# A change to a kernel

A Trainium2 kernel in raw Bass. Each change is traced through the code before it is run; then its result is given, and at the end why.

## The inputs

From the reference program:

~~~python
D_MODEL = 1024
BATCH = 1
SEQ = 512
DEPTH = 2
N_META = 16
BLOCK_Q = 128
N_HEADS_SB = 8
N_HEADS_FOX = 8
HEAD_DIM = D_MODEL // (N_HEADS_SB + N_HEADS_FOX)
D_SB = N_HEADS_SB * HEAD_DIM
D_FOX = N_HEADS_FOX * HEAD_DIM
D_IN_ATTN = 3 * D_SB + 3 * D_FOX + N_HEADS_FOX
D_FF = 2816
POOL_WINDOWS = (2, 4, 8, 16)
N_POOL_GROUPS = len(POOL_WINDOWS)
POOL_GROUP = D_MODEL // N_POOL_GROUPS
RMS_EPS = 1e-6
N_EVEN = (DEPTH + 1) // 2
N_ODD = DEPTH // 2
kernel_name = "hybrid_stickbreak_fox_pool_macaron"
_drawn_inputs = setup_inputs
def setup_inputs(seed: int = 0) -> dict:
    key = jax.random.key(seed)
    ks = jax.random.split(key, 20)
    f32 = jnp.float32
    nrm = lambda k, shp, s: jax.random.normal(k, shp, f32) * s
    return {
        "x": nrm(ks[0], (BATCH, SEQ, D_MODEL), 1.0),
        "meta_tokens": nrm(ks[1], (N_META, D_MODEL), 1.0),
        "g_ffn1": 1.0 + nrm(ks[2], (DEPTH, D_MODEL), 0.02),
        "w_ffn1_in": nrm(ks[3], (DEPTH, D_MODEL, 2 * D_FF), D_MODEL ** -0.5),
        "w_ffn1_out": nrm(ks[4], (DEPTH, D_FF, D_MODEL), D_FF ** -0.5),
        "g_mix": 1.0 + nrm(ks[5], (DEPTH, D_MODEL), 0.02),
        "g_ffn2": 1.0 + nrm(ks[6], (DEPTH, D_MODEL), 0.02),
        "w_ffn2_in": nrm(ks[7], (DEPTH, D_MODEL, 2 * D_FF), D_MODEL ** -0.5),
        "w_ffn2_out": nrm(ks[8], (DEPTH, D_FF, D_MODEL), D_FF ** -0.5),
        "w_attn_in": nrm(ks[9], (N_EVEN, D_MODEL, D_IN_ATTN), D_MODEL ** -0.5),
        "b_forget": 2.0 + nrm(ks[10], (N_EVEN, N_HEADS_FOX), 0.1),
        "w_attn_out": nrm(ks[11], (N_EVEN, D_SB + D_FOX, D_MODEL), (D_SB + D_FOX) ** -0.5),
        "w_pool": nrm(ks[12], (N_ODD, N_POOL_GROUPS, POOL_GROUP, POOL_GROUP), POOL_GROUP ** -0.5),
        "pool_scale": 1.0 + nrm(ks[13], (N_ODD, D_MODEL), 0.02),
        "g_final": 1.0 + nrm(ks[14], (D_MODEL,), 0.02),
    }
def setup_inputs(seed=0):
    import zlib
    import numpy as np
    out = dict(_drawn_inputs(seed))
    spreads = {}
    factors = {'g_ffn1': 4.646,
     'g_mix': 3.177,
     'g_ffn2': 5.957,
     'b_forget': 49.592,
     'pool_scale': 18.685,
     'g_final': 8.22}
    for name, (base, spread) in spreads.items():
        noise = np.random.default_rng([zlib.crc32(name.encode()), seed]).standard_normal(out[name].shape)
        drawn = base * np.exp(spread * noise) if base else spread * noise
        out[name] = __import__('jax').numpy.asarray(drawn.astype(out[name].dtype))
    for name, factor in factors.items():
        out[name] = (out[name] * factor).astype(out[name].dtype)
    return out
~~~

## The kernel

This version passes the check below. Parts that the changes do not touch are left out, as marked.

~~~python
import concourse.bass as bass
from concourse import mybir
from contextlib import ExitStack
import numpy as np
F32 = mybir.dt.float32
F32R = mybir.dt.float32r
ACT = mybir.ActivationFunctionType
ALU = mybir.AluOpType
AXX = mybir.AxisListType.X
P = 128
D = 1024
DK = D // P
META = 16
SEQ = 512
T = META + SEQ
# ... lines 16 to 20 left out
QKV, QKV_PLAIN = 24, 4
# ... lines 22 to 26 left out
HD = 64
# ... lines 28 to 31 left out
RING = 4
UNIT = 8 * P
AHEAD = 2
QT = 5
MASKED = -3.0e38
BAND = P + max(WINDOWS) - 1
STEPS = 8
# ... lines 39 to 41 left out
        self.kind, self.n0, self.t0, self.x0, self.s0, self.xg0 = kind, n0, t0, x0, s0, xg0
        self.gain, self.which, self.layer, self.last, self.swapped = gain, which, layer, last, swapped
        self.late = n0 == 0 or last
        self.blocks = []
        self.pairs = []
# ... lines 47 to 50 left out
        self.s, self.n, self.t, self.f, self.head, self.role, self.f0 = s, n, t, f, head, role, f0
# ... lines 52 to 58 left out
def plan():
# ... lines 60 to 64 left out
    for at, (kind, which, layer, gain) in enumerate(order):
        ph = Phase(kind, n, t, x, s, xg, gain, which, layer, at == len(order) - 1, swapped)
        out.append(ph)
        if kind == "ffn":
            f, chain, begun = 0, [], 0
            def put(role, at_, f0, tile):
                nonlocal made, whole, outs, n
                p = Pair(made, n, tile, at_, len(chain), role, f0, whole, outs, rows)
                chain.append(p)
                made, n = made + 1, n + 2
                if role == "out":
                    outs += 1
                else:
                    whole += 1
                return p
# ... lines 80 to 116 left out
def trunk(nc, x, meta_tokens, g_ffn1, w_ffn1_in, w_ffn1_out, g_mix, g_ffn2, w_ffn2_in, w_ffn2_out,
# ... lines 118 to 122 left out
    with ctx:
        def sb(name, shape, dt=F32, at=ctx):
            return at.enter_context(nc.sbuf_tensor(name, shape, dt))
        def sem(name):
            return ctx.enter_context(nc.semaphore(name))
        h = sb("h", [P, DK, T])
        b0_hi = sb("b0_hi", [P, DK, T], F32R)
        b0_lo = sb("b0_lo", [P, DK, T], F32R)
        raw_all = sb("raw_all", [P, RING * UNIT])
        raw = [raw_all[:, i * UNIT:(i + 1) * UNIT] for i in range(RING)]
        w_hi = [sb(f"w_hi{i}", [P, UNIT], F32R) for i in range(RING)]
        w_lo = [sb(f"w_lo{i}", [P, UNIT], F32R) for i in range(RING)]
        norm = ExitStack()
        rinv = sb("rinv", [P, T], F32, norm)
        sumsq = sb("sumsq", [P, T], F32, norm)
        sq = sb("sq", [P, T], F32, norm)
        norm.close()
        norm = ExitStack()
# ... lines 141 to 147 stand in the diff
        neg_tri = sb("neg_tri", [P, P])
# ... lines 149 to 187 left out
        late = ExitStack()
# ... lines 189 to 192 left out
        v_tok = sb("v_tok", [P, 2, QT, SEQ], F32, late)
        head_v = [sb(f"head_v{i}", [P, 2, QT, P], F32, late) for i in range(2)]
        sb_kk, sb_qq, sb_ql, fx_qq, fx_kk, fx_qc, fx_kc = ([None, None] for _ in range(7))
        for e in (1, 0):
# ... lines 197 to 199 left out
            if e == 0:
                fg_only = ExitStack()
                fg_room = sb("fg_room", [NH, 4, T], F32, fg_only)
                fg_only.close()
            sb_qq[e] = sb(f"sb_qq{e}", [P, T], F32R, late)
            sb_ql[e] = sb(f"sb_ql{e}", [P, T], F32R, late)
# ... lines 206 to 212 stand in the diff
        qk_hi = [sb(f"qk_hi{i}", [P, T], F32R, late) for i in range(2)]
        qk_lo = [sb(f"qk_lo{i}", [P, T], F32R, late) for i in range(2)]
        c_room = sb("c_room", [P, 4 * T], F32R, late)
        first_probs = sb("first_probs", [P, META], F32, late)
        first_turned = sb("first_turned", [P, META], F32, late)
# ... lines 218 to 232 stand in the diff
        qk_dram = nc.dram_tensor("qk_dram", [2, 16, P, T], F32).ap()
        B = ((b0_hi, b0_lo), (b1_hi, b1_lo))
        psum = [ctx.enter_context(nc.psum_tensor(f"pair{i}", [P, 2, 512], F32)) for i in range(4)]
# ... lines 236 to 238 left out
        unit_done = sem("unit_done")
        drained = sem("drained")
# ... lines 241 to 293 left out
        p2_done = sem("p2_done")
        p5_done = sem("p5_done")
        p6_done = sem("p6_done")
        p7_done = sem("p7_done")
# ... lines 298 to 332 left out
        first_masked, first_max, first_exp, first_inv, first_p, first_zero, stick_tail = (sem(n) for n in (
            "first_masked first_max first_exp first_inv first_p first_zero stick_tail").split())
# ... lines 335 to 338 left out
        top_first_out = sem("top_first_out")
        top_second_out = sem("top_second_out")
# ... lines 341 to 345 left out
        tri_ready = sem("tri_ready")
        v_zero = sem("v_zero")
        sp_high = sem("sp_high")
# ... lines 349 to 365 left out
        def stick_cols(g):
            return stick_tile(g)[2] + (2 * META if g % 4 == 0 else 0)
        def z_psum(g):
            return psum[0][:, g % 2, :]
        def fox_tile(g):
            return META + (g % 4) * P, 2 * META + P - META + (g % 4) * P
        def probs_pad(s):
            return probs[s][:, META + (s + 1) * P:(s + 2) * P]
        def s_psum(g):
            return psum[1][:, 0, :] if g % 2 == 0 else psum[2][:, :, :].rearrange("p a b -> p (a b)")
        FIRST_S = 384
# ... lines 377 to 436 left out
        def count_ge(eng, sem_, count, apart=False):
            if isinstance(count, int) and count <= 0:
                return
            if apart:
                wait_apart(eng, sem_, count)
            else:
                eng.wait_ge(sem_, count)
        def steps(eng, step, drain):
            for g in range(STEPS):
                step(0, g, True)
            with eng.Fori(1, NH // 2) as hp:
# ... lines 448 to 459 stand in the diff
        def strip_of(u):
# ... lines 461 to 466 left out
        def v_turned_out(eng, r, copy):
            kind, jt = r // QT, r % QT
            _, kn = key_tile(jt)
            eng.wait_ge(vt_turned, r + 1)
            if jt == QT - 1:
                eng.wait_ge(v_pad, kind + 1)
            copy(v_tok[0:kn, kind, jt, :], v_bank(r)[0:kn, :]).then_inc(vt_odd if r % 2 else vt_even, 1)
# ... lines 474 to 480 stand in the diff
                    sp.dma_start(dst.bitcast(F32), src).then_inc(staged[e], 16)
                def part(v, tile):
                    return qk_dram[v, bass.ds(tile, 1), rows, :].rearrange("a p t -> (a p) t")
                put(sb_qq[e][0:HD, :], part(0, hp))
                put(sb_qq[e][HD:P, :], part(0, hp))
                put(sb_ql[e][0:HD, :], part(1, hp))
# ... lines 487 to 502 stand in the diff
                sp.wait_ge(qk_stored[i], 32 * 8)
            sp.wait_ge(c_stored, 16)
            sp.wait_ge(aug_ones, 3)
# ... lines 506 to 519 stand in the diff
                    stage_qk(hp, e)
                    sp.wait_ge(fx_pv, STEPS * (hp - 1) + 4 * (e + 1))
                    stage_v(hp, e)
# ... lines 523 to 527 left out
        def attn_pe(pe, ph, product, out_first, sums, pair, third, fourth, X, A):
            for j in range(QKV_PLAIN):
# ... lines 530 to 534 left out
                if j == 0:
                    sums(ph.s0, ph.x0, ph.n0, False)
                    pe.wait_ge(wf_split, 2)
                    for k in range(DK):
                        for w, v in ((wf_hi, 0), (wf_hi, 1), (wf_lo, 0)):
                            for e in range(2):
                                mm = nc.tensor.matmul(psum[2][0:NH, e, 0:HALF], w[:, k, :],
                                                      X[v][:, k, e * HALF:(e + 1) * HALF],
# ... lines 543 to 550 stand in the diff
                t0, kn = key_tile(jt)
                if r == 0 or r == QT:
                    done = last_p.head - 1 if r == 0 else last_p.head + 1
                    pe.wait_ge(top_first_out, done)
                    pe.wait_ge(top_second_out, done)
                    pe.wait_ge(bottom_out, done)
                if r == 2:
# ... lines 558 to 581 stand in the diff
                count_ge(pe, w_done, c - 1)
# ... lines 583 to 596 left out
            def fox_scores(hp, g):
                e, s, c = g // 4, g % 4, STEPS * hp + g
                q0, nk = fox_tile(g)
# ... lines 600 to 611 left out
            def sticks(hp, g):
                e, s, c = g // 4, g % 4, STEPS * hp + g
                k0, q0, nq = stick_tile(g)
# ... lines 615 to 627 left out
            def turn(hp, g):
                e, s, c = g // 4, g % 4, STEPS * hp + g
                q0, nk = fox_tile(g)
                pe.wait_ge(p_done, c + 1)
                if s == 0:
                    pe.wait_ge(first_exp, 2 * hp + e + 1)
                sc = s_psum(g)
                for b in range(s + 2):
                    cols = slice(b * P, (b + 1) * P)
                    mm = nc.tensor.transpose(sc[:, cols], probs[s][:, cols], ident[:, :])
                if s == 0:
                    pe.wait_ge(first_p, 2 * hp + e + 1)
                    mm = nc.tensor.transpose(sc[0:META, FIRST_T:FIRST_T + P], first_probs[:, :], ident[:, :])
                mm.then_inc(p_turned, 1)
            def stick_values(hp, g):
                e, s, c = g // 4, g % 4, STEPS * hp + g
                k0, q0, nq = stick_tile(g)
                w = weight[g % 2]
                if g == 0:
# ... lines 647 to 652 stand in the diff
                if s == 0:
                    nc.tensor.matmul(o_main[:, 0, SEQ - META:SEQ], head_v[e][:, 0, QT - 1, :], w[:, nq:nq + META],
# ... lines 655 to 658 left out
            def fox_values(hp, g):
# ... lines 660 to 663 left out
                q0, _ = fox_tile(g)
# ... lines 665 to 668 left out
                if s == 0:
                    mm = nc.tensor.matmul(o_first[:, 1, :], head_v[e][:, 1, 0, :], first_turned[:, :],
                                          start=False, stop=True, skip_group_check=True)
# ... lines 672 to 687 stand in the diff
                    fox_values(*v)
                if t is not None:
                    turn(*t)
# ... lines 691 to 693 left out
            def pe_drain():
# ... lines 695 to 697 left out
                turn(last, 7)
                fox_values(last, 5)
                stick_values(last, 6)
# ... lines 701 to 706 stand in the diff
            out_first(n1, X)
            for m in range(1, DK):
                product(n1 + m, m % RING, DK, X, False)
        def attn_act(act, ph, split, tail, root, a_high, s23_high, s14_high, a22_high, p1_copy, u2_copy, u4_copy, X, A):
            act.wait_ge(consts2, 2)
            nc.scalar.activation(tri_r[:, :], neg_tri[:, :], ACT.Copy).then_inc(tri_ready, 1)
            act.wait_ge(fg_landed, 32)
            nc.scalar.activation(wf_hi[:, :, :], wf_raw[:, :, :], ACT.Copy).then_inc(wf_split, 1)
            act.wait_ge(drained, ph.n0)
            for k in range(DK):
                kh, kk = k // KH, k % KH
                nc.scalar.activation(qkv_x[:, 2 * kh:2 * kh + 2, kk * HALF:(kk + 1) * HALF],
                                     h[:, k, :].rearrange("p (a b) -> p a b", a=2), ACT.Copy,
                                     scale=gains[:, ph.gain_mix * DK + k:ph.gain_mix * DK + k + 1]).then_inc(x_gained, 1)
# ... lines 721 to 731 left out
            def top_high(p):
                if p.f < QK:
                    act.wait_ge(top_first_out, p.head + 1)
                    act.wait_ge(top_second_out, p.head + 1)
                    qk_high(p.f)
            def bottom_high(p):
# ... lines 738 to 743 stand in the diff
            act.wait_ge(fg_step, 2)
            nc.scalar.activation(fg_abs, fg, ACT.Abs).then_inc(fg_act, 1)
            act.wait_ge(fg_act, 1)
            nc.scalar.activation(fg_abs, fg_abs, ACT.Exp, scale=-1.0).then_inc(fg_act, 1)
            act.wait_ge(fg_act, 2)
            nc.scalar.activation(fg_abs, fg_abs, ACT.Ln, bias=1.0).then_inc(fg_act, 1)
# ... lines 750 to 762 left out
            for p in ph.pairs:
# ... lines 764 to 770 stand in the diff
                    top_high(prev)
# ... lines 772 to 779 stand in the diff
                if prev is not None:
                    bottom_high(prev)
# ... lines 782 to 834 stand in the diff
                count_ge(act, sb_pv, c - 1)
                nc.scalar.activation(weight[g % 2][:, 0:stick_cols(g)], z_psum(g)[:, 0:stick_cols(g)],
                                     ACT.Exp).then_inc(w_done, 1)
            def o_upper(hp):
                wait_apart(act, fx_pv, STEPS * hp + STEPS)
                nc.scalar.activation(o_firsts(X[0], hp), o_first, ACT.Copy).then_inc(o_hi, 1)
                for kind in range(2):
                    nc.scalar.activation(o_tile(X[0], hp, kind), o_main[:, kind, :], ACT.Copy).then_inc(o_hi, 1)
# ... lines 843 to 855 left out
        def attn_dve(dve, ph, split, tail, inverse, clear_sums, weight_sums_13, weight_sum_2, weight_sum_4, a_low, a22_low,
# ... lines 857 to 895 left out
            def c12_out(p):
                dve.wait_ge(unit_done, p.n + 1)
                room_free(p.f)
                cols = in_half(1, False)
                nc.vector.scalar_tensor_tensor(room_of(p.f)[:, cols], psum[0][:, p.q, 0:HALF], scale_of(p.f), rinv[:, cols],
                                               ALU.mult, ALU.mult).then_inc(top_second_out, 1)
            def c22_out(p):
                dve.wait_ge(p7_done, p.s + 1)
                dve.wait_ge(u4_out, p.s + 1)
                room_free(p.f + 1)
                nc.vector.tensor_tensor(room_of(p.f + 1)[:, in_half(1, False)], psum[2][:, p.q, 0:HALF],
                                        qkv_parts[:, U4_PART, :], ALU.subtract).then_inc(drained, 1)
            def c21_out(p):
                dve.wait_ge(unit_done, p.n + 2)
                dve.wait_ge(u2_out, p.s + 1)
                room_free(p.f + 1)
                nc.vector.tensor_tensor(room_of(p.f + 1)[:, in_half(0, False)], psum[2][:, p.q, 0:HALF],
                                        qkv_parts[:, U2[p.q], :], ALU.subtract).then_inc(drained, 1)
            def bottom_scaled(p):
                dve.wait_ge(drained, p.n + 2)
                o = room_of(p.f + 1)
                nc.vector.scalar_tensor_tensor(o, o, scale_of(p.f + 1), rinv[:, :], ALU.mult, ALU.mult).then_inc(bottom_out, 1)
# ... lines 918 to 948 left out
            for p in ph.pairs:
# ... lines 950 to 968 left out
                if prev is None:
# ... lines 970 to 984 stand in the diff
# ... lines 985 to 989 left out
                elif p.f == QK + 2:
# ... lines 991 to 1008 stand in the diff
                diag = sc[:, q0:q0 + P]
# ... lines 1010 to 1014 left out
                nc.vector.tensor_reduce(stats[:, g % 2, 0:1], sc[:, 0:nk], AXX, ALU.max, negate=True).then_inc(max_done, 1)
                if s == 0:
                    dve.wait_ge(first_masked, 2 * hp + e + 1)
                    nc.vector.tensor_reduce(stats[0:META, 2, 0:1], diag, AXX, ALU.max, negate=True).then_inc(first_max, 1)
                w = stick_cols(g)
# ... lines 1020 to 1028 stand in the diff
                    dve.wait_ge(sp_masked, c)
                    dve.wait_ge(stick_ready, c)
# ... lines 1031 to 1033 left out
                        dve.wait_ge(stick_tail, 2 * hp + e + 1)
# ... lines 1035 to 1042 stand in the diff
                dve.wait_ge(p_exp, c + 1)
                nc.vector.reciprocal(stats[:, g % 2, 2:3], stats[:, g % 2, 1:2]).then_inc(p_inv, 1)
                dve.wait_ge(p_inv, c + 1)
                p = probs[s][:, 0:nk]
                nc.vector.tensor_scalar(p, p, stats[:, g % 2, 2:3], None, ALU.mult).then_inc(p_done, 1)
                if s == 0:
                    dve.wait_ge(first_exp, 2 * hp + e + 1)
# ... lines 1050 to 1053 left out
            def fox_turned(hp, g):
                s, c = g % 4, STEPS * hp + g
                dve.wait_ge(p_turned, c + 1)
                count_ge(dve, fx_pv, c - 3)
                src = s_psum(g)
                if s == 0:
                    nc.vector.tensor_copy(first_turned[0:META, :], src[0:META, FIRST_T:FIRST_T + META])
                nc.vector.tensor_copy(turned_p[s][:, :, :],
                                      src[:, 0:(s + 2) * P].rearrange("p (b q) -> p b q", q=P)).then_inc(pt_out, 1)
            def o_lower(hp):
                dve.wait_ge(o_hi, 3 * hp + 1)
                nc.vector.tensor_tensor(o_firsts(X[1], hp), o_first, o_firsts(X[0], hp), ALU.subtract).then_inc(o_split, 1)
                for kind in range(2):
                    dve.wait_ge(o_hi, 3 * hp + kind + 2)
                    nc.vector.tensor_tensor(o_tile(X[1], hp, kind), o_main[:, kind, :], o_tile(X[0], hp, kind),
                                            ALU.subtract).then_inc(o_split, 1)
# ... lines 1070 to 1075 stand in the diff
            split(n1 + AHEAD, AHEAD)
# ... lines 1077 to 1097 left out
        def _(sp):
# ... lines 1099 to 1123 left out
            for ph in PHASES:
                if ph.kind == "ffn":
                    wi, wo = w_in[ph.which][ph.layer], w_out[ph.which][ph.layer]
                    for n0, t0, f0, nf, plain, pairs in ph.blocks:
                        for u in range(3 if n0 == 0 else 0, 2 * plain):
                            fetch_to(n0 + u, u % RING, DK, strip(wi, 0, DK, (f0 + u // 2) * P + (u % 2) * FF))
                        for p in pairs:
                            free = pairs[p.head - 2].n + 2 if p.head >= 2 else None
# ... lines 1132 to 1177 left out
            def split(n, j):
                if isinstance(n, int) and n >= UNITS:
                    return
                land_wait(act, n, j)
                if not isinstance(n, int) or n >= RING:
                    act.wait_ge(unit_done, n - RING + 1)
                nc.scalar.activation(w_hi[j][:, :], raw[j][:, :], ACT.Copy).then_inc(hi_ready, 1)
# ... lines 1185 to 1520 left out
            def split(n, j):
                if isinstance(n, int) and n >= UNITS:
                    return
                dve.wait_ge(hi_ready, n + 1)
                nc.vector.tensor_tensor(w_lo[j][:, :], raw[j][:, :], w_hi[j][:, :], ALU.subtract).then_inc(lo_ready, 1)
# ... lines 1526 to 2012 left out
        def _(pe):
# ... lines 2014 to 2104 left out
            def third_product(ph, A, p):
                pe.wait_ge(u4_out, p.s + 1)
                pe.wait_ge(s14_lo, p.s + 1)
                seventh(psum[0][:, p.q, 0:width(ph.last)], 2, HALF_K, rhs_3(ph, A, p), False).then_inc(unit_done, 1)
# ... lines 2109 to 2118 left out
            def pair_pe(ph, fi, X, A, pairs, p):
# ... lines 2120 to 2154 left out
                seventh(z, 1, HALF_K, rhs_7(ph, X, p), prev is not None, 0 if prev is not None else 2).then_inc(p7_done, 1)
# ... lines 2156 to 2158 left out
                    pe.wait_ge(t1_lo, p.u)
# ... lines 2160 to 2166 stand in the diff
                pe.wait_ge(lo_ready, p.n + 1)
                if prev is None:
                    pe.wait_ge(drained, last_in(p.n, 0) + 1)
                elif two is not None:
                    pe.wait_ge(top_second_out, two.head + 1)
# ... lines 2172 to 2180 left out
                seventh(x, 0, HALF_K, rhs_2(ph, X, p), False).then_inc(p2_done, 1)
# ... lines 2182 to 2184 left out
                    pe.wait_ge(s23_lo, p.s + 1)
# ... lines 2186 to 2191 stand in the diff
                if prev is None:
# ... lines 2193 to 2195 left out
                seventh(y, 2, 0, qkv_operand(T1), False).then_inc(p5_done, 1)
# ... lines 2197 to 2345 left out
            for ph in PHASES:
                X, A = B[ph.swapped], B[not ph.swapped]
                if ph.kind == "ffn":
                    fi = FFNS.index(ph)
                    for b, (n0, t0, f0, nf, plain, pairs) in enumerate(ph.blocks):
# ... lines 2351 to 2360 left out
                        last_p = pairs[-1]
# ... lines 2362 to 2372 left out
                        for m in range(1, 5 if ph.last and b == len(ph.blocks) - 1 else DK):
# ... lines 2374 to 2383 left out
                            if ph.last and b == len(ph.blocks) - 1:
                                for turned_m in (() if m == 1 else (0,) if m == 2 else (1,) if m == 3 else (2, 3)):
# ... lines 2386 to 2392 stand in the diff
            n1, nf = UNITS - DK, PHASES[-1].blocks[-1][3]
# ... lines 2394 to 2417 left out
        def _(pool):
# ... lines 2419 to 2432 left out
            for ph in PHASES:
# ... lines 2434 to 2436 left out
                def ones_and_pad(e):
                    at = 3 * e
                    nc.gpsimd.memset(fx_qc[e][HD:HD + 4, :].bitcast(F32), 1.0).then_inc(aug_ones, 1)
                    pool.wait_ge(aug_ones, at + 1)
                    nc.gpsimd.memset(fx_kc[e][HD:HD + 4, :].bitcast(F32), 1.0).then_inc(aug_ones, 1)
                    pool.wait_ge(aug_ones, at + 2)
                    nc.gpsimd.memset(sb_kk[e][:, T:SEQ + P].bitcast(F32), 0.0).then_inc(aug_ones, 1)
                    pool.wait_ge(aug_ones, at + 3)
# ... lines 2445 to 2450 left out
                    pool.dma_start(qk_dram[1, qi], qk_lo[qi % 2][:, :].bitcast(F32)).then_inc(qk_stored[qi % 2], 16)
# ... lines 2452 to 2458 stand in the diff
                pool.dma_start(c_dram.rearrange("k h t -> h k t"), c_parts[:, :, :].bitcast(F32)).then_inc(c_stored, 16)
# ... lines 2460 to 2470 stand in the diff
                        both = t[:, nq:nq + 2 * META].rearrange("p (a b) -> p a b", a=2)
                        nc.gpsimd.affine_select(out=both, in_=both, compare_op=ALU.is_gt, fill=0.0, base=0,
                                                pattern=[[0, 2], [1, META]], channel_multiplier=-1)
                    ahead = META if g % 4 == 3 else 0
                    own = t[:, 0:P - ahead]
                    nc.gpsimd.affine_select(out=own, in_=own, compare_op=ALU.is_gt, fill=0.0, base=ahead,
                                            pattern=[[1, P - ahead]], channel_multiplier=-1).then_inc(done, 1)
# ... lines 2478 to 2503 stand in the diff
                    b = band[:, i, :]
# ... lines 2505 to 2529 left out
~~~

## The check

Each version is built for the chip and then run in the instruction-level simulator with its race detector on. The run must end, and the outputs must be finite and agree with the reference within bounds. A version can fail by a data race, a semaphore race, a deadlock, NaN or inf, wrong values, a read of memory that it has not written, or a refusal by the build. The simulator fills memory that was never written with NaN and refuses most reads of bytes that still belong to an earlier tile.

## Change 1, to the kernel above

~~~diff
--- before.py
+++ after.py
@@ -141,7 +141,10 @@
         norm_room = sb("norm_room", [P, T], F32, norm)
         qkv_parts = sb("qkv_parts", [P, 4, HALF], F32, norm)
         norm.close()
-        t4_norm = sb("t4_norm", [P, 3, T], F32R)
+        norm = ExitStack()
+        t4_norm = sb("t4_norm", [P, 3, T], F32R, norm)
+        norm.close()
+        even = sb("even", [P, 3 * T])
         gains = sb("gains", [P, 8 * DK])
         ident = sb("ident", [P, P])
         ones = sb("ones", [P, P])
@@ -206,7 +209,7 @@
             fx_qq[e] = sb(f"fx_qq{e}", [P, T], F32R, late)
             fx_kk[e] = sb(f"fx_kk{e}", [P, T], F32R, late)
             if e == 1:
-                stats = sb("stats", [P, 44], F32, late)[:, 0:12].rearrange("p (a b) -> p a b", a=3)
+                stats = sb("stats", [P, 44], F32, late)[:, 32:44].rearrange("p (a b) -> p a b", a=3)
         v_rows = sb("v_rows", [P, 8, T], F32, late)
         qk_room = sb("qk_room", [P, 2 * T], F32, late)
         qk_tmp = [qk_room[:, i * T:(i + 1) * T] for i in range(2)]
@@ -218,15 +221,15 @@
         c_parts = c_room[0:NH, :].rearrange("p (k t) -> p k t", k=4)
         late.close()
         spare = [v_rows[:, i, :] for i in range(8)]
-        log1p = spare[0:2]
-        softplus = spare[2:4]
-        weight = spare[4:6]
-        stick = spare[6]
+        log1p = [even[:, 0:META + 3 * P], spare[0]]
+        softplus = [even[:, META + 3 * P:2 * (META + 3 * P)], spare[1]]
+        weight = [even[:, 2 * (META + 3 * P):3 * (META + 3 * P)], spare[2]]
+        stick = spare[3]
         sp_hi, sp_lo = qk_hi, qk_lo
         turned_p = []
         for i, at in enumerate((0, 2 * P, 5 * P, 9 * P)):
             turned_p.append(c_room[:, at:at + (i + 2) * P].rearrange("p (b q) -> p b q", q=P).bitcast(F32))
-        probs = [qk_room[:, 5 * P:7 * P], spare[7], sq, qk_room[:, 0:5 * P]]
+        probs = [qk_room[:, 5 * P:7 * P], even[:, 3 * (META + 3 * P):3 * T], sq, qk_room[:, 0:5 * P]]
         fg, fg_abs, fg_sum, fg_one = (fg_room[:, i, :] for i in range(4))
         qkv_x = v_rows[:, :, :].rearrange("p (b a) t -> p b (a t)", a=2)
         c_dram = nc.dram_tensor("c_dram", [4, NH, T], F32).ap()
@@ -448,12 +451,14 @@
                 for g in range(STEPS):
                     step(hp, g, False)
             drain()
+        def first_of_all(hp, g):
+            return isinstance(hp, int) and hp == 0 and g == 0
         def before(hp, g, lag, first):
             if g >= lag:
                 return hp, g - lag
             return None if first else (hp - 1, g - lag + STEPS)
         def v_bank(r):
-            i, bank = {2: (2, 0), 7: (1, 1), 8: (2, 1), 9: (2, 0)}.get(r, (3, r % 2))
+            i, bank = {2: (2, 0), 7: (1, 1)}.get(r, (3, r % 2))
             return psum[i][:, bank, :]
         def parts_of(p):
             return qkv_parts if p.qkv else parts
@@ -474,7 +479,7 @@
         def key_tile(jt):
             return jt * P, min(P, T - jt * P)
         def stage_heads(sp, ph, fetch_out):
-            def stage_qk(hp, e):
+            def stage_qk(hp, e, free=None):
                 rows = slice(HD * e, HD * (e + 1))
                 head = 2 * hp + e
                 def put(dst, src):
@@ -487,16 +492,18 @@
                 put(sb_ql[e][HD:P, :], part(1, hp))
                 put(sb_kk[e][0:HD, 0:T], part(0, hp + 4))
                 put(sb_kk[e][HD:P, 0:T], part(1, hp + 4))
-                put(fx_qq[e][0:HD, :], part(0, hp + 8))
-                put(fx_qq[e][HD:P, :], part(1, hp + 8))
                 put(fx_qc[e][0:HD, :], part(0, hp + 8))
-                put(fx_kk[e][0:HD, :], part(0, hp + 12))
-                put(fx_kk[e][HD:P, :], part(0, hp + 12))
                 put(fx_kc[e][0:HD, :], part(1, hp + 12))
                 put(fx_qc[e][HD:HD + 2, :], c_dram[0:2, bass.ds(head, 1), :].rearrange("k a t -> (k a) t"))
                 put(fx_kc[e][HD + 2:HD + 4, :], c_dram[2:4, bass.ds(head, 1), :].rearrange("k a t -> (k a) t"))
-            def stage_v(hp, e):
-                for kind in range(2):
+                if free is not None:
+                    sp.wait_ge(unit_done, free)
+                put(fx_qq[e][0:HD, :], part(0, hp + 8))
+                put(fx_qq[e][HD:P, :], part(1, hp + 8))
+                put(fx_kk[e][0:HD, :], part(0, hp + 12))
+                put(fx_kk[e][HD:P, :], part(0, hp + 12))
+            def stage_v(hp, e, kinds=(0, 1)):
+                for kind in kinds:
                     sp.dma_start(head_v[e][:, kind, :, HD * e:HD * (e + 1)],
                                  v_tok[:, kind, :, bass.ds((2 * hp + e) * HD, HD)]).then_inc(staged_v[e], 16)
             for i in range(2):
@@ -506,14 +513,13 @@
             stage_qk(0, 0)
             for j in range(4):
                 fetch_out(j)
-            sp.wait_ge(vt_even, QT)
-            sp.wait_ge(vt_odd, QT)
-            sp.wait_ge(v_zero, 2)
-            stage_v(0, 0)
-            stage_v(0, 1)
-            sp.wait_ge(unit_done, ph.n0 + QKV)
             sp.wait_ge(aug_ones, 6)
-            stage_qk(0, 1)
+            stage_qk(0, 1, ph.n0 + QKV)
+            for kind in range(2):
+                sp.wait_ge(vt_even, 2 * kind + 3)
+                sp.wait_ge(vt_odd, 3 * kind + 2)
+                for e in range(2):
+                    stage_v(0, e, (kind,))
             with sp.Fori(1, 4) as hp:
                 for e in range(2):
                     sp.wait_ge(s_done, STEPS * (hp - 1) + 4 * (e + 1))
@@ -543,8 +549,6 @@
                                                       start=(k == 0 and w is wf_hi and v == 0),
                                                       stop=(k == DK - 1 and w is wf_lo))
                     mm.then_inc(fg_mm, 1)
-            for p in ph.pairs:
-                pair(p)
             last_p = ph.pairs[-1]
             def turn_v(r):
                 kind, jt = r // QT, r % QT
@@ -558,24 +562,12 @@
                     pe.wait_ge(drained, last_p.n)
                 elif r == 4:
                     pe.wait_ge(vt_even, 1)
-                elif r == 7:
-                    pe.wait_ge(drained, ph.n0 + QKV)
-                elif 2 < r < 7:
-                    pe.wait_ge(vt_odd if r % 2 else vt_even, (r - 2) // 2 + 1)
+                elif r > 2 and r != 7:
+                    pe.wait_ge(vt_odd, r // 2 - (r == 9)) if r % 2 else pe.wait_ge(vt_even, r // 2)
                 for a in range(4):
                     mm = nc.tensor.transpose(v_bank(r)[0:kn, a * P:(a + 1) * P],
                                              v_rows[:, 4 * kind + a, t0:t0 + kn], ident[:, :])
                 mm.then_inc(vt_turned, 1)
-            turn_v(0)
-            turn_v(1)
-            third(last_p)
-            turn_v(2)
-            fourth(last_p)
-            turn_v(3)
-            turn_v(4)
-            pe.wait_ge(tri_ready, 1)
-            pe.wait_ge(top_second_out, last_p.head + 1)
-            pe.wait_ge(top_first_out, last_p.head + 1)
             def stick_scores(hp, g):
                 e, s, c = g // 4, g % 4, STEPS * hp + g
                 k0, q0, nq = stick_tile(g)
@@ -647,6 +639,11 @@
                     count_ge(pe, o_split, 3 * hp - 1)
                 if s == 0:
                     pe.wait_ge(staged_v[e], 32 * hp + 32)
+                    if isinstance(hp, int) and hp == 0:
+                        pe.wait_ge(v_zero, e + 1)
+                if first_of_all(hp, g):
+                    pe.wait_ge(vt_even, QT)
+                    pe.wait_ge(vt_odd, QT)
                 pe.wait_ge(w_masked, c + 1)
                 mm = nc.tensor.matmul(o_main[:, 0, q0 - META:SEQ], head_v[e][:, 0, 3 - s, :], w[:, 0:nq],
                                       start=(g == 0), stop=True, skip_group_check=True)
@@ -672,16 +669,24 @@
                 mm.then_inc(fx_pv, 1)
             def pe_step(hp, g, first):
                 v, t = before(hp, g, 3, first), before(hp, g, 1, first)
+                if first and g == 0:
+                    return
                 if first and g == 1:
-                    for r in range(QT, 2 * QT):
-                        turn_v(r)
+                    pe.wait_ge(top_second_out, last_p.head + 1)
+                    t = None
                 stick_scores(hp, g)
                 if v is not None and g != 3:
                     stick_values(*v)
                 if first and g == 1:
-                    pe.wait_ge(vt_even, QT)
-                    pe.wait_ge(vt_odd, QT)
+                    pe.wait_ge(drained, ph.n0 + QKV)
+                    pe.wait_ge(vt_even, 2)
                 fox_scores(hp, g)
+                if first and g == 1:
+                    for r in range(QT, QT + 3):
+                        turn_v(r)
+                elif first and g == 2:
+                    for r in range(QT + 3, 2 * QT):
+                        turn_v(r)
                 if t is not None:
                     sticks(*t)
                 if v is not None and g != 3:
@@ -701,6 +706,24 @@
                 fox_values(last, 6)
                 stick_values(last, 7)
                 fox_values(last, 7)
+            def first_scores():
+                pe.wait_ge(top_second_out, last_p.head)
+                pe.wait_ge(top_first_out, last_p.head)
+                stick_scores(0, 0)
+                fox_scores(0, 0)
+            for p in ph.pairs[:-1]:
+                pair(p, None)
+            pair(last_p, first_scores)
+            turn_v(0)
+            turn_v(1)
+            third(last_p)
+            pe.wait_ge(tri_ready, 1)
+            sticks(0, 0)
+            turn(0, 0)
+            turn_v(2)
+            fourth(last_p)
+            turn_v(3)
+            turn_v(4)
             steps(pe, pe_step, pe_drain)
             n1 = ph.n0 + QKV
             pe.wait_ge(o_split, 3 * NH // 2 - 3)
@@ -738,6 +761,32 @@
                 if p.f < QK:
                     act.wait_ge(bottom_out, p.head + 1)
                     qk_high(p.f + 1)
+            def act_log(hp, g):
+                c = STEPS * hp + g
+                b = log1p[g % 2][:, 0:stick_cols(g)]
+                act.wait_ge(z_done, c + 1)
+                count_ge(act, sp_done, c - 1)
+                nc.scalar.activation(b, z_psum(g)[:, 0:stick_cols(g)], ACT.Abs).then_inc(abs_done, 1)
+                act.wait_ge(abs_done, c + 1)
+                nc.scalar.activation(b, b, ACT.Exp, scale=-1.0).then_inc(exp_done, 1)
+                act.wait_ge(exp_done, c + 1)
+                nc.scalar.activation(b, b, ACT.Ln, bias=1.0).then_inc(ln_done, 1)
+            def act_probs(hp, g):
+                s, c = g % 4, STEPS * hp + g
+                q0, nk = fox_tile(g)
+                act.wait_ge(max_done, c + 1)
+                if s == 0:
+                    act.wait_ge(first_max, 2 * hp + g // 4 + 1)
+                count_ge(act, p_turned, c - 1)
+                nc.scalar.activation(probs[s][:, 0:nk], s_psum(g)[:, 0:nk], ACT.Exp, bias=stats[:, g % 2, 0:1],
+                                     accum_out=stats[:, g % 2, 1:2]).then_inc(p_exp, 1)
+                if s == 0:
+                    nc.scalar.activation(first_probs[0:META, :], s_psum(g)[0:META, FIRST_S:FIRST_S + META], ACT.Exp,
+                                         bias=stats[0:META, 2, 0:1], accum_out=stats[0:META, 2, 1:2]).then_inc(first_exp, 1)
+            def act_split(hp, g):
+                c, w = STEPS * hp + g, stick_cols(g)
+                act.wait_ge(sp_masked, c + 1)
+                nc.scalar.activation(sp_hi[g % 2][:, 0:w], softplus[g % 2][:, 0:w], ACT.Copy).then_inc(sp_high, 1)
             p, nxt = ph.pairs[0], ph.pairs[1]
             plain_qk_high(0)
             t_high(T3)
@@ -764,7 +813,6 @@
                 prev = ph.pairs[p.head - 1] if p.head else None
                 two = ph.pairs[p.head - 2] if p.head >= 2 else None
                 nxt = ph.pairs[p.head + 1] if p.head + 1 < len(ph.pairs) else None
-                n1 = ph.n0 + QKV
                 if prev is not None:
                     p1_copy(ph, p, two)
                     s14_high(p, prev)
@@ -772,8 +820,7 @@
                     if nxt is not None:
                         a_high(nxt)
                     else:
-                        act.wait_ge(p2_done, p.s + 1)
-                        split(n1, 0)
+                        nc.scalar.preload_act_table_set("natural_log_exp_and_others")
                     u2_copy(ph, p, two)
                 if nxt is not None:
                     a22_high(nxt, prev)
@@ -782,53 +829,40 @@
                 if nxt is not None:
                     s23_high(nxt)
                 else:
-                    act.wait_ge(p7_done, p.s + 1)
-                    split(n1 + 1, 1)
+                    act_log(0, 0)
+                    act.wait_ge(first_zero, 5)
+                    act_probs(0, 0)
                 u4_copy(ph, p, prev)
+                if nxt is None:
+                    act_split(0, 0)
                 if p.f == QK:
                     act.wait_ge(fg_step, 5)
                     nc.scalar.activation(c_parts[:, 0, :], fg_sum, ACT.Copy).then_inc(c_high, 1)
                     nc.scalar.activation(c_parts[:, 2, :], fg_sum, ACT.Copy, scale=-1.0).then_inc(c_high, 1)
-            nc.scalar.preload_act_table_set("natural_log_exp_and_others")
             def copy(dst, src):
                 return nc.scalar.activation(dst, src, ACT.Copy)
             act.wait_ge(s14_lo, ph.pairs[-1].s + 1)
             for r in range(1, QT, 2):
                 v_turned_out(act, r, copy)
-            act.wait_ge(first_zero, 4)
             def act_step(hp, g, first):
-                s, c = g % 4, STEPS * hp + g
+                if first and g == 0:
+                    return
                 if g == 3 and not first:
                     o_upper(hp - 1)
-                b = log1p[g % 2][:, 0:stick_cols(g)]
-                act.wait_ge(z_done, c + 1)
-                count_ge(act, sp_done, c - 1)
-                nc.scalar.activation(b, z_psum(g)[:, 0:stick_cols(g)], ACT.Abs).then_inc(abs_done, 1)
-                act.wait_ge(abs_done, c + 1)
-                nc.scalar.activation(b, b, ACT.Exp, scale=-1.0).then_inc(exp_done, 1)
-                act.wait_ge(exp_done, c + 1)
-                nc.scalar.activation(b, b, ACT.Ln, bias=1.0).then_inc(ln_done, 1)
+                act_log(hp, g)
                 t = before(hp, g, 1, first)
                 if t is not None:
                     stick_weight(*t)
-                q0, nk = fox_tile(g)
-                act.wait_ge(max_done, c + 1)
-                if s == 0:
-                    act.wait_ge(first_max, 2 * hp + g // 4 + 1)
-                count_ge(act, p_turned, c - 1)
+                if first and g == 2:
+                    act.wait_ge(first_zero, 6)
+                act_probs(hp, g)
+                if first and g < 3:
+                    v_turned_out(act, 5 if g == 1 else 9, copy)
+                act_split(hp, g)
                 if first and g == 1:
-                    act.wait_ge(first_zero, 6)
-                nc.scalar.activation(probs[s][:, 0:nk], s_psum(g)[:, 0:nk], ACT.Exp, bias=stats[:, g % 2, 0:1],
-                                     accum_out=stats[:, g % 2, 1:2]).then_inc(p_exp, 1)
-                if s == 0:
-                    nc.scalar.activation(first_probs[0:META, :], s_psum(g)[0:META, FIRST_S:FIRST_S + META], ACT.Exp,
-                                         bias=stats[0:META, 2, 0:1], accum_out=stats[0:META, 2, 1:2]).then_inc(first_exp, 1)
-                if first and g == 0:
-                    for r in range(QT, 2 * QT, 2):
-                        v_turned_out(act, r, copy)
-                w = stick_cols(g)
-                act.wait_ge(sp_masked, c + 1)
-                nc.scalar.activation(sp_hi[g % 2][:, 0:w], softplus[g % 2][:, 0:w], ACT.Copy).then_inc(sp_high, 1)
+                    v_turned_out(act, 7, copy)
+                if first and g > 4 and g < 7:
+                    split(ph.n0 + QKV + g - 5, g - 5)
             def stick_weight(hp, g):
                 c = STEPS * hp + g
                 act.wait_ge(sticks_done, c + 1)
@@ -970,15 +1004,11 @@
                     qk_low(3)
                 elif nxt is not None:
                     a_low(nxt)
-                else:
-                    split(ph.n0 + QKV, 0)
                 if prev is not None:
                     c21_out(prev)
                     bottom_scaled(prev)
                 if nxt is not None:
                     a22_low(nxt)
-                else:
-                    split(ph.n0 + QKV + 1, 1)
                 if prev is not None and prev.f < QK:
                     qk_low(prev.f + 1)
                 if p.f == QK:
@@ -991,18 +1021,8 @@
                     dve.wait_ge(c_high, 2)
                     nc.vector.tensor_tensor(c_parts[:, 1, :], fg_sum, c_parts[:, 0, :], ALU.subtract).then_inc(c_low, 1)
                     nc.vector.tensor_tensor(c_parts[:, 3, :], c_parts[:, 0, :], fg_sum, ALU.subtract).then_inc(c_low, 1)
-            last_p = ph.pairs[-1]
-            c22_out(last_p)
-            v_turned_out(dve, 0, nc.vector.tensor_copy)
-            c12_out(last_p)
-            v_turned_out(dve, 2, nc.vector.tensor_copy)
-            c21_out(last_p)
-            bottom_scaled(last_p)
-            v_turned_out(dve, 4, nc.vector.tensor_copy)
-            def dve_step(hp, g, first):
+            def dve_scores(hp, g):
                 e, s, c = g // 4, g % 4, STEPS * hp + g
-                if g == 3 and not first:
-                    o_lower(hp - 1)
                 q0, nk = fox_tile(g)
                 sc = s_psum(g)
                 dve.wait_ge(s_done, c + 1)
@@ -1020,9 +1040,15 @@
                 dve.wait_ge(ln_done, c + 1)
                 nc.vector.scalar_tensor_tensor(softplus[g % 2][:, 0:w], z_psum(g)[:, 0:w], 0.0, log1p[g % 2][:, 0:w],
                                                ALU.max, ALU.add).then_inc(sp_done, 1)
+            def dve_step(hp, g, first):
+                e, s, c = g // 4, g % 4, STEPS * hp + g
                 if first and g == 0:
-                    for r in range(QT + 1, 2 * QT, 2):
-                        v_turned_out(dve, r, nc.vector.tensor_copy)
+                    return
+                if g == 3 and not first:
+                    o_lower(hp - 1)
+                dve_scores(hp, g)
+                if first and g < 3:
+                    v_turned_out(dve, QT + 2 * g - 1, nc.vector.tensor_copy)
                 if s > 0:
                     _, q1, nq = stick_tile(g - 1)
                     count_ge(dve, sticks_done, c)
@@ -1035,8 +1061,15 @@
                     nc.vector.tensor_tensor(stick[:, q1:T], stick[:, q1:T], softplus[(g - 1) % 2][:, 0:nq],
                                             ALU.add).then_inc(stick_ready, 1)
                 t = before(hp, g, 1, first)
-                if t is not None:
+                if t is not None and not (first and g == 1):
                     fox_turned(*t)
+                dve_probs(hp, g)
+                if first and g > 4 and g < 7:
+                    split(ph.n0 + QKV + g - 5, g - 5)
+            def dve_probs(hp, g):
+                e, s, c = g // 4, g % 4, STEPS * hp + g
+                q0, nk = fox_tile(g)
+                w = stick_cols(g)
                 dve.wait_ge(sp_high, c + 1)
                 nc.vector.tensor_tensor(sp_lo[g % 2][:, 0:w], softplus[g % 2][:, 0:w], sp_hi[g % 2][:, 0:w],
                                         ALU.subtract).then_inc(sp_low, 1)
@@ -1070,6 +1103,17 @@
             def dve_drain():
                 fox_turned(NH // 2 - 1, 7)
                 o_lower(NH // 2 - 1)
+            last_p = ph.pairs[-1]
+            dve_scores(0, 0)
+            c22_out(last_p)
+            dve_probs(0, 0)
+            v_turned_out(dve, 0, nc.vector.tensor_copy)
+            c12_out(last_p)
+            fox_turned(0, 0)
+            v_turned_out(dve, 2, nc.vector.tensor_copy)
+            c21_out(last_p)
+            bottom_scaled(last_p)
+            v_turned_out(dve, 4, nc.vector.tensor_copy)
             steps(dve, dve_step, dve_drain)
             clear_sums(ph.s0)
             n1 = ph.n0 + QKV
@@ -2160,7 +2204,7 @@
                 pe.wait_ge(s14_lo, p.s + 1)
                 pe.wait_ge(u2_out, p.s + 1)
                 seventh(y, 2, 0, rhs_5(ph, X, A, p), False).then_inc(p5_done, 1)
-            def qkv_pe(ph, X, p):
+            def qkv_pe(ph, X, p, ahead):
                 prev = ph.pairs[p.head - 1] if p.head else None
                 two = ph.pairs[p.head - 2] if p.head >= 2 else None
                 y, x, z = (psum[i][:, p.q, 0:HALF] for i in range(3))
@@ -2186,6 +2230,8 @@
                 seventh(y, 1, 0, qkv_operand(T2), False).then_inc(p6_done, 1)
                 if prev is not None:
                     fourth_product(ph, None, X, prev)
+                if ahead is not None:
+                    ahead()
                 if two is not None:
                     pe.wait_ge(drained, two.n + 2)
                 seventh(z, 1, HALF_K, qkv_operand(T3), prev is not None, 0 if prev is not None else 2).then_inc(p7_done, 1)
@@ -2386,7 +2432,7 @@
                                     pe.wait_ge(scaled, turned_m + 1)
                                     turn_y(turned_m, range(4), 1)
                 elif ph.kind == "attn":
-                    attn_pe(pe, ph, product, out_first, sums, lambda p: qkv_pe(ph, X, p), lambda p: third_product(ph, X, p),
+                    attn_pe(pe, ph, product, out_first, sums, lambda p, ahead: qkv_pe(ph, X, p, ahead), lambda p: third_product(ph, X, p),
                             lambda p: fourth_product(ph, None, X, p), X, A)
                 else:
                     pool_pe(ph, X)
@@ -2452,7 +2498,7 @@
                 nc.gpsimd.memset(first_probs[:, :], 0.0).then_inc(first_zero, 1)
                 pool.wait_ge(first_zero, 1)
                 nc.gpsimd.memset(first_turned[:, :], 0.0).then_inc(first_zero, 1)
-                for i, s in enumerate((0, 3)):
+                for i, s in enumerate((0, 3, 1)):
                     pool.wait_ge(first_zero, 2 + i)
                     nc.gpsimd.memset(probs_pad(s), 0.0).then_inc(first_zero, 1)
                 pool.wait_ge(c_low, 2)
@@ -2460,11 +2506,6 @@
                 pool.wait_ge(s14_lo, ph.pairs[-1].s + 1)
                 nc.gpsimd.memset(v_tok[:, 0, QT - 1, :], 0.0).then_inc(v_pad, 1)
                 pool.wait_ge(v_pad, 1)
-                pool.wait_ge(drained, ph.n0 + QKV)
-                nc.gpsimd.memset(v_tok[:, 1, QT - 1, :], 0.0).then_inc(v_pad, 1)
-                pool.wait_ge(v_pad, 2)
-                nc.gpsimd.memset(probs_pad(2), 0.0).then_inc(first_zero, 1)
-                pool.wait_ge(first_zero, 5)
                 def mask(t, g, done):
                     _, q0, nq = stick_tile(g)
                     if g % 4 == 0:
@@ -2478,26 +2519,35 @@
                 def weight_mask(hp, g):
                     wait_apart(pool, w_done, STEPS * hp + g + 1)
                     mask(weight[g % 2], g, w_masked)
-                def pool_step_(hp, g, first):
+                def softplus_mask(hp, g):
                     wait_apart(pool, sp_done, STEPS * hp + g + 1)
                     mask(softplus[g % 2], g, sp_masked)
+                softplus_mask(0, 0)
+                pool.wait_ge(p5_done, ph.pairs[-1].s + 1)
+                nc.gpsimd.memset(v_tok[:, 1, QT - 1, :], 0.0).then_inc(v_pad, 1)
+                pool.wait_ge(v_pad, 2)
+                ones_and_pad(1)
+                pool.wait_ge(drained, ph.n0 + QKV)
+                pool.wait_ge(first_zero, 5)
+                nc.gpsimd.memset(probs_pad(2), 0.0).then_inc(first_zero, 1)
+                pool.wait_ge(first_zero, 6)
+                def pool_step_(hp, g, first):
+                    if not (first and g == 0):
+                        softplus_mask(hp, g)
                     t = before(hp, g, 1, first)
                     if t is not None:
                         weight_mask(*t)
                     if g % 4 == 0:
                         if first and g == 0:
-                            pool.wait_ge(vt_turned, 2 * QT)
-                            nc.gpsimd.memset(probs_pad(1), 0.0).then_inc(first_zero, 1)
-                            pool.wait_ge(first_zero, 6)
+                            pool.wait_ge(vt_turned, QT)
                         else:
                             wait_apart(pool, sticks_done, STEPS * hp + g)
                         nc.gpsimd.memset(stick, 0.0).then_inc(stick_ready, 1)
-                    if first and g == 0:
-                        pool.wait_ge(stick_ready, 1)
+                    if first and g == 1:
+                        pool.wait_ge(unit_done, ph.n0 + QKV)
                         for e in range(2):
-                            nc.gpsimd.memset(head_v[e][:, :, :, :], 0.0).then_inc(v_zero, 1)
+                            nc.gpsimd.memset(head_v[e][:, :, :, HD * (1 - e):HD * (2 - e)], 0.0).then_inc(v_zero, 1)
                             pool.wait_ge(v_zero, e + 1)
-                        ones_and_pad(1)
                 steps(pool, pool_step_, lambda: weight_mask(NH // 2 - 1, 7))
                 pool.wait_ge(drained, ph.n0 + QKV + DK + 1)
                 for i, w in enumerate(WINDOWS):
~~~

### Trace

1. Hunks in order.
 - `t4_norm` is allocated and closed, and `even` [P, 3*T] takes the same bytes.
 - `stats` uses columns 32:44 of its 44.
 - `log1p`, `softplus` and `weight` slot 0 and `probs[1]` move into `even`. Slot 1 becomes `spare[0..2]`, and `stick` becomes `spare[3]`.
 - `v_bank` sends r=8 and r=9 to psum[3].
 - `stage_qk` puts fx_qq/fx_kk last, behind `free`. `stage_v` goes by kind.
 - PE: `turn_v` waits change, `first_scores` runs inside the last pair, sticks(0,0) and turn(0,0) run before step 1, and turns 5..9 sit in steps 1 and 2.
 - ACT and DVE: step 0 is pulled forward, and the two splits move to g=5 and g=6.
 - Pool: pads are reordered, softplus_mask(0,0) is early, and `head_v` is zeroed by half in step 1.

2. Sizes. META+3P = 400, so `even` holds 0:400, 400:800, 800:1200 and 1200:1584, and the last is 384 columns. turn for s=1 reads s+2 = 3 blocks, 384 columns, and `probs_pad(1)` is 272:384, inside. Even g means s = 0 or 2. The widths implied by `o_main[:, 0, q0 - META:SEQ]` are T-q0, that is 144+32 = 176 for key block 384 and 400 for key block 128. Odd g reaches 512, in a 528 column row. All fit. Space is unchanged by `even`, which equals `t4_norm` in size.

3. Does anything still read `t4_norm` when `even` is written? The first write is Pool's `probs_pad(1)`, then act_log(0,0). The lines that use `t4_norm` are left out. The qkv operands printed are T1, T2, T3 and X, so no clash is visible. This stays open.

4. Are PSUM banks free for `first_scores`? Twenty paired units give ten heads; with alternating `q` the last pair has q=1. stick_scores(0,0) writes psum[0] bank 0 and fox_scores(0,0) writes psum[1] bank 0, last used by the previous pair. `top_second_out >= last_p.head` covers c12 of the previous pair, and `top_first_out` the other. The last pair's third product goes to psum[0][:, 1], a different bank. Closed by those two waits.

5. Cycle around the last pair? PE issues first_scores before p7. ACT: act_log(0,0) needs z_done 1, then first_zero 5, then max_done 1. DVE's dve_scores(0,0) gives max_done before it waits ln_done, which ACT has already issued. Pool's first_zero reaches 5 with 1+1+3 memsets, none of which needs step 0. ACT's u4_copy follows and feeds c22_out. act_split waits sp_masked 1, from Pool's softplus_mask(0,0), which needs sp_done 1; DVE issues that before c22_out. Then dve_probs gives sp_low and p_done, and PE passes third (u4_out), sticks and turn. It moves.

6. Does sticks(0,0) need the stick memset? Pool issues the memset after `vt_turned >= QT`, and turn_v(4) comes after sticks(0,0) on PE, so a wait there would lock. DVE updates `stick` only for s > 0, and its counts are c, with the memset as the first. The body of sticks is left out; the printed use suggests s=0 has no carried part. Not a finding.

7. `turn_v` waits. r=2 uses psum[2] bank 0 after `drained >= last_p.n`. r=3 waits vt_odd 1, r=4 waits vt_even 1. r=5: vt_odd 5//2 = 2, so r=3 left psum[3] bank 1. r=6: vt_even 3, so r=4 left bank 0. r=7: psum[1] bank 1, no wait of its own, but step 1 has `pe.wait_ge(drained, ph.n0 + QKV)` before it, and r=5 waited top_first_out. r=8: vt_even 4, r=6 out. r=9: vt_odd 4-1 = 3, r=5 out. Each count names the right earlier tile.

8. fox_scores(0,1) writes bank 0 of psum[2], released by `vt_even 2` (r=2 copied); bank 1 is drained by QKV. stick_scores(0,1) into psum[0] bank 1 follows `top_second_out >= last_p.head + 1`. Ordered.

9. Copies in steps 1 and 2. ACT takes 5, 7, 9; DVE takes 6 (g=1) and 8 (g=2) by QT+2g-1. DVE g=1 copies r=6 before its wait on sticks_done 1, already met. DVE g=2 waits vt_turned 9; PE's turn_v(8) needs only vt_even 4. ACT's r=9 needs v_pad 2, which Pool gives before its steps. ACT's first_zero 6 at g=2 comes from Pool after `drained`, which DVE reaches in c21_out(last_p) without Pool. No cycle.

10. v_rows reuse. `log1p[1]` is row 0, written after z_done 2, on PE behind turns 0..4; the Trainium skill's TensorE page says matmuls complete in program order. `stick`, row 3, waits vt_turned 5. Rows 4 to 7 stay V data until turns 5..9. No step-0 buffer lies in v_rows now, so early writes do not touch live rows.

11. Early fox_turned(0,0) writes `turned_p[0]` over c_parts. The DMA that reads c_parts is c_stored; SP waits it before stage_qk(0,0), and PE's scores follow the staging, then s_done to DVE. `first_turned` was cleared at count 2, and ACT waited 5 before first_exp. Both are ordered by chain. The sp_hi/sp_lo tiles are likewise behind qk_stored.

12. V staging. Kind 0: vt_even 3 (r=0,2,4), vt_odd 2 (r=1,3). Kind 1: 5 and 5. Each e gets two DMAs, 32 in all, which PE waits in full. Pool zeroes columns HD*(1-e):HD*(2-e); SP writes HD*e:HD*(e+1): disjoint. PE waits `v_zero, e + 1` at s=0 and both vt counts before writing o_main in psum[3]. Nothing unwritten is read.

13. stage_qk reorder: the same twelve puts of 16. The Trainium skill's DMA page says completion is not FIFO, so only the full count means anything; the PE wait is left out. For e=1 the fx_qq/fx_kk puts follow unit_done QKV. The sb_*, fx_qc and fx_kc puts need aug_ones 6, after p5 of the last pair; what they overlay is set in unprinted allocation lines. `stats` at 32:44 fits 44.

14. Moved splits. ACT at g=5, 6 splits n1 and n1+1, waiting unit_done n-3, met; DVE follows by hi_ready. Both precede split(n1+2). Ring slots are fetched before by fetch_out. The n1 removed from ACT's loop may be rebound in left-out lines; DVE and PE bind it again. `pair(p, None)` matches the new lambda. The table preload before the Copy work is harmless: the Trainium skill's ScalarE page puts copy and abs in every set.

15. Weighing: no printed line fails. The riskiest new access is act_log(0,0) on psum[0] bank 0 and `even` amid the last pair. The PSUM part is closed by `pe.wait_ge(top_second_out, last_p.head)`; the SBUF part rests on unprinted uses of `t4_norm`. The likeliest fault, if any, would be a race through an overlay, then a lock at sticks(0,0). The forecast is a pass.

Verdict before the run: it passes the check (chance of passing: 73 in 100).

### Result

The version read memory that it had not written, or went out of bounds.

~~~text
RuntimeError: Attempt to read data for sbuf tensor qkv_parts (id: 22) accessed memory that's potentially conflicting with
  - even (line 125, 
~~~

## Trying a fix

Step 3 left this open. The message, cut after `line 125,`, names `even` as holding bytes that `qkv_parts` reads. `norm_room` plus `qkv_parts` is 3T columns, like `t4_norm` and `even`, so closing `t4_norm` puts `even` over rinv (0:528) and `qkv_parts` (528:1584). softplus slot 0 (400:800) and `probs_pad(1)` (1472:1584) are written while c22_out and c21_out still read `qkv_parts`; log1p slot 0 hits rinv, which c12_out and bottom_scaled read. weight slot 0 and probs[1] also overlap sq, which is probs[2]. A repair needs places dead at each first write. qk_room holds log1p, softplus and probs[0]; rinv and sumsq take weight and probs[1] after the last pair; probs[3] takes V rows 4 and 5 after turn 9. Fresh room would cost 6336 bytes per partition, so existing bytes are reused.

~~~diff
--- before.py
+++ after.py
@@ -142,8 +142,5 @@
         qkv_parts = sb("qkv_parts", [P, 4, HALF], F32, norm)
         norm.close()
-        norm = ExitStack()
-        t4_norm = sb("t4_norm", [P, 3, T], F32R, norm)
-        norm.close()
-        even = sb("even", [P, 3 * T])
+        t4_norm = sb("t4_norm", [P, 3, T], F32R)
         gains = sb("gains", [P, 8 * DK])
         ident = sb("ident", [P, P])
@@ -222,7 +219,7 @@
         late.close()
         spare = [v_rows[:, i, :] for i in range(8)]
-        log1p = [even[:, 0:META + 3 * P], spare[0]]
-        softplus = [even[:, META + 3 * P:2 * (META + 3 * P)], spare[1]]
-        weight = [even[:, 2 * (META + 3 * P):3 * (META + 3 * P)], spare[2]]
+        log1p = [qk_room[:, 0:META + 3 * P], spare[0]]
+        softplus = [qk_room[:, META + 3 * P:2 * (META + 3 * P)], spare[1]]
+        weight = [rinv, spare[2]]
         stick = spare[3]
         sp_hi, sp_lo = qk_hi, qk_lo
@@ -230,5 +227,6 @@
         for i, at in enumerate((0, 2 * P, 5 * P, 9 * P)):
             turned_p.append(c_room[:, at:at + (i + 2) * P].rearrange("p (b q) -> p b q", q=P).bitcast(F32))
-        probs = [qk_room[:, 5 * P:7 * P], even[:, 3 * (META + 3 * P):3 * T], sq, qk_room[:, 0:5 * P]]
+        probs = [qk_room[:, 2 * (META + 3 * P):2 * T], sumsq, sq,
+                 v_rows[:, 4:6, :].rearrange("p a t -> p (a t)")[:, 0:5 * P]]
         fg, fg_abs, fg_sum, fg_one = (fg_room[:, i, :] for i in range(4))
         qkv_x = v_rows[:, :, :].rearrange("p (b a) t -> p b (a t)", a=2)
@@ -831,5 +829,5 @@
                 else:
                     act_log(0, 0)
-                    act.wait_ge(first_zero, 5)
+                    act.wait_ge(first_zero, 3)
                     act_probs(0, 0)
                 u4_copy(ph, p, prev)
@@ -851,9 +849,11 @@
                     o_upper(hp - 1)
                 act_log(hp, g)
+                if first and g == 1:
+                    act.wait_ge(bottom_out, ph.pairs[-1].head + 1)
                 t = before(hp, g, 1, first)
                 if t is not None:
                     stick_weight(*t)
-                if first and g == 2:
-                    act.wait_ge(first_zero, 6)
+                if first and g < 4:
+                    act.wait_ge(first_zero, g + 3)
                 act_probs(hp, g)
                 if first and g < 3:
@@ -2499,5 +2499,5 @@
                 pool.wait_ge(first_zero, 1)
                 nc.gpsimd.memset(first_turned[:, :], 0.0).then_inc(first_zero, 1)
-                for i, s in enumerate((0, 3, 1)):
+                for i, s in enumerate((0,)):
                     pool.wait_ge(first_zero, 2 + i)
                     nc.gpsimd.memset(probs_pad(s), 0.0).then_inc(first_zero, 1)
@@ -2529,7 +2529,8 @@
                 ones_and_pad(1)
                 pool.wait_ge(drained, ph.n0 + QKV)
+                for i, s in enumerate((1, 2)):
+                    pool.wait_ge(first_zero, 3 + i)
+                    nc.gpsimd.memset(probs_pad(s), 0.0).then_inc(first_zero, 1)
                 pool.wait_ge(first_zero, 5)
-                nc.gpsimd.memset(probs_pad(2), 0.0).then_inc(first_zero, 1)
-                pool.wait_ge(first_zero, 6)
                 def pool_step_(hp, g, first):
                     if not (first and g == 0):
@@ -2549,4 +2550,8 @@
                             nc.gpsimd.memset(head_v[e][:, :, :, HD * (1 - e):HD * (2 - e)], 0.0).then_inc(v_zero, 1)
                             pool.wait_ge(v_zero, e + 1)
+                    if first and g == 2:
+                        pool.wait_ge(vt_turned, 2 * QT)
+                        nc.gpsimd.memset(probs_pad(3), 0.0).then_inc(first_zero, 1)
+                        pool.wait_ge(first_zero, 6)
                 steps(pool, pool_step_, lambda: weight_mask(NH // 2 - 1, 7))
                 pool.wait_ge(drained, ph.n0 + QKV + DK + 1)
~~~

No early write now reaches rinv or `qkv_parts`: pads 1 and 2 follow `drained`, weight(0,0) follows the last `bottom_out`, and pad 3 follows all ten turns. qk_room divides as 400 + 400 + 256 = 1056, and the allocation total returns to the passing kernel's. The first_zero counts become 3, 4, 5 and 6. Those waits form no printed cycle. The risk lies in left-out uses of sumsq or rinv, and in another fault of the early step 0, such as an overlay under stats or the e=1 tiles. Chance of passing: 66 in 100.

The patched version passed the check.

The patch removes `even`, and the run shows that the new places pass together; it was not run on a chip. The message does not print which write to `even` the read met, and the values of `U4_PART` and `U2` are left out. So which of `softplus` slot 0 and `probs_pad(1)` reaches a part that `c22_out` or `c21_out` reads cannot be told from the printed lines. The patch cures the overlap and keeps the early step 0. It gives up some overlap: ACT waits for the last `bottom_out`, and `probs_pad(3)` waits for all ten turns. "softplus slot 0 (400:800)" is the slot; step 0 writes 400:576. The allocation total did not have to return to the passing kernel's: `even` is as large as `t4_norm`, so change 1 had left it as it was. No run tested the move of `probs[1]` off `sq` alone.

## Why change 1 failed

The deciding rule is the message's: the simulator refuses most reads of one tensor that touch bytes which a write to another tensor has taken and which still belong to it. The tensors share bytes because each `norm.close()` hands them to the next ones. Sharing is allowed as long as, at each hand-over, every read and write of the one tensor is ordered before the first write of the other, and the other reads only what it has itself written since.

Before the change, `log1p`, `softplus`, `weight` and `probs[1]` lay in `v_rows`, and `probs[2]`, in `sq`, was first written after `drained` reached `ph.n0 + QKV`. So none of these writes met `rinv` or a live part.

By the code a chip would be harmed too: `act_log(0, 0)` writes `even` 0:176, over `rinv`, and sp_done of step 0 writes 400:576, over `rinv` and part 0. Both come before `c12_out(last_p)` and `bottom_scaled(last_p)` multiply by `rinv`. Not run on a chip.

The trace in hindsight. Step 3 asked only "Does anything still read `t4_norm`" and left the overlay open on its left-out uses. The two closed `norm` stacks printed above that line were enough to list the other tensors on those bytes. Step 15 repeated the error.

Step 2 checked sizes but not `probs[2]`, which is still `sq` at 1056:1584 and contains `probs[1]` at 1200:1584. `act_probs(0, 2)` asks `p_turned` only for 1, and its other printed waits do not cover `turn(0, 1)`, so it could overwrite `probs[1]` before that turn. `weight` slot 0 (800:1200) overlaps `probs[2]` as well, at 1056:1200. The patched version puts `probs[1]` in `sumsq` and `weight` slot 0 in `rinv`, both away from `sq`.

Step 9 says that DVE reaches `c21_out(last_p)` "without Pool". That is false: `dve_probs(0, 0)` comes before it and waits `sp_high`, and ACT gives that only after `sp_masked` from Pool's `softplus_mask(0, 0)`. There is still no cycle there, since Pool does that mask before it waits for `drained`.

Step 13's "twelve puts" is fourteen: ten before the `free` wait and four after.

To carry over. When a tensor is placed over a closed `ExitStack`, list every tensor that earlier closed stacks put on those bytes, with column ranges, and set each one's last read and last write before the hand-over against the new tensor's first write, pad memsets included.
